# Pacing of the HGRN value reloads on the SP queue, and the waits in front of them

A Trainium2 kernel in raw Bass, reviewed for correctness before it was run.

## The reference

~~~python
import math
import jax
import jax.numpy as jnp
from jax import lax
import numpy as np
D_MODEL = 1024
BATCH = 1
SEQ = 1024
DEPTH = 1
N_META = 16
RMS_EPS = 1e-6
MASK_VALUE = -1e30
LB_FLOOR = 1e-30
S5_WIDTH = D_MODEL // 4
S5_GROUP_CH = 16
S5_GROUPS = S5_WIDTH // S5_GROUP_CH
S5_STATE = 64
S5_DT_MIN = 1e-3
S5_DT_MAX = 1e-1
HGRN_WIDTH = D_MODEL // 4
HGRN_HEADS = 4
HGRN_HEAD_DIM = HGRN_WIDTH // HGRN_HEADS
HGRN_CHUNK = 64
ATTN_WIDTH = D_MODEL // 2
ATTN_HEADS = 4
ATTN_V_DIM = ATTN_WIDTH // ATTN_HEADS
ATTN_QK_DIM = ATTN_V_DIM // 2
ATTN_BLOCK = 128
ROPE_THETA = 10000.0
MIX_WIDTH = S5_WIDTH + HGRN_WIDTH + ATTN_WIDTH
IN_SECTION_WIDTHS = (S5_WIDTH, HGRN_WIDTH, HGRN_WIDTH, HGRN_WIDTH, HGRN_WIDTH, ATTN_WIDTH, ATTN_WIDTH, ATTN_WIDTH)
IN_WIDTH = sum(IN_SECTION_WIDTHS)
MOE_GROUPS = 4
MOE_EXPERTS_PER_GROUP = 4
MOE_EXPERTS = MOE_GROUPS * MOE_EXPERTS_PER_GROUP
MOE_TOP_K = 2
MOE_FF = 512
kernel_name = 'hymba_s5_hgrn2_diffattn_hmoe'
def rms_norm(x, gain):
    xf = x.astype(jnp.float32)
    y = xf * lax.rsqrt(jnp.mean(xf * xf, axis=-1, keepdims=True) + RMS_EPS)
    return (y * gain.astype(jnp.float32)).astype(x.dtype)
def rotary_tables(length):
    inv_freq = 1.0 / (ROPE_THETA ** (jnp.arange(0, ATTN_QK_DIM, 2, dtype=jnp.float32) / ATTN_QK_DIM))
    ang = jnp.arange(length, dtype=jnp.float32)[:, None] * inv_freq[None, :]
    ang = jnp.concatenate([ang, ang], axis=-1)
    return jnp.cos(ang), jnp.sin(ang)
def apply_rope(t, cos, sin):
    tf = t.astype(jnp.float32)
    t1, t2 = jnp.split(tf, 2, axis=-1)
    rot = jnp.concatenate([-t2, t1], axis=-1)
    c = cos[:, None, None, :]
    s = sin[:, None, None, :]
    return (tf * c + rot * s).astype(t.dtype)
def _cmul(ar, ai, br, bi):
    return ar * br - ai * bi, ar * bi + ai * br
def s5_mixer(u, lam_re, lam_im, log_dt, b_re, b_im, c_re, c_im, d_skip, w_glu):
    f32 = jnp.float32
    bsz, length, _ = u.shape
    uf = u.astype(f32).reshape(bsz, length, S5_GROUPS, S5_GROUP_CH)
    lr = lam_re.astype(f32)
    li = lam_im.astype(f32)
    dt = jnp.exp(log_dt.astype(f32))[:, None]
    mag = jnp.exp(lr * dt)
    abar_r = mag * jnp.cos(li * dt)
    abar_i = mag * jnp.sin(li * dt)
    den = lr * lr + li * li
    zr = abar_r - 1.0
    zi = abar_i
    fr = (zr * lr + zi * li) / den
    fi = (zi * lr - zr * li) / den
    bb_r, bb_i = _cmul(fr[..., None], fi[..., None], b_re.astype(f32), b_im.astype(f32))
    xr = jnp.einsum('blgc,gnc->blgn', uf, bb_r)
    xi = jnp.einsum('blgc,gnc->blgn', uf, bb_i)
    ar = jnp.broadcast_to(abar_r[None, None], (1, length, S5_GROUPS, S5_STATE))
    ai = jnp.broadcast_to(abar_i[None, None], (1, length, S5_GROUPS, S5_STATE))
    def combine(e1, e2):
        a1r, a1i, s1r, s1i = e1
        a2r, a2i, s2r, s2i = e2
        na_r, na_i = _cmul(a2r, a2i, a1r, a1i)
        ns_r, ns_i = _cmul(a2r, a2i, s1r, s1i)
        return na_r, na_i, ns_r + s2r, ns_i + s2i
    _, _, sr, si = lax.associative_scan(combine, (ar, ai, xr, xi), axis=1)
    y = jnp.einsum('blgn,gcn->blgc', sr, c_re.astype(f32)) - jnp.einsum('blgn,gcn->blgc', si, c_im.astype(f32))
    y = y.reshape(bsz, length, S5_WIDTH) + d_skip.astype(f32) * u.astype(f32)
    g = jax.nn.gelu(y)
    gl = g @ w_glu.astype(f32)
    out = gl[..., :S5_WIDTH] * jax.nn.sigmoid(gl[..., S5_WIDTH:])
    return out.astype(u.dtype)
def _gla_chunk(state, q, k, v, log_f):
    c = q.shape[2]
    cum = jnp.cumsum(log_f, axis=2)
    causal = jnp.tril(jnp.ones((c, c), dtype=bool))[None, None, :, :, None]
    rel = cum[:, :, :, None, :] - cum[:, :, None, :, :]
    decay = jnp.where(causal, jnp.exp(jnp.where(causal, rel, 0.0)), 0.0)
    scores = jnp.einsum('bhtd,bhsd,bhtsd->bhts', q, k, decay)
    out = jnp.einsum('bhts,bhsv->bhtv', scores, v) + jnp.einsum('bhtd,bhdv->bhtv', q * jnp.exp(cum), state)
    last = cum[:, :, -1:, :]
    new_state = jnp.exp(last[:, :, 0, :, None]) * state + jnp.einsum('bhsd,bhsv->bhdv', k * jnp.exp(last - cum), v)
    return new_state, out
def hgrn2_mixer(zq, zf, zi, zg, lower_bound, norm_g):
    f32 = jnp.float32
    bsz, length, _ = zq.shape
    def heads(t):
        return t.astype(f32).reshape(bsz, length, HGRN_HEADS, HGRN_HEAD_DIM).transpose(0, 2, 1, 3)
    q = jax.nn.silu(heads(zq))
    v = heads(zi)
    lb = lower_bound.astype(f32).reshape(1, HGRN_HEADS, 1, HGRN_HEAD_DIM)
    log_f = jnp.logaddexp(jnp.log(jnp.maximum(lb, LB_FLOOR)), jnp.log1p(-lb) + jax.nn.log_sigmoid(heads(zf)))
    k = -jnp.expm1(log_f)
    state0 = jnp.zeros((bsz, HGRN_HEADS, HGRN_HEAD_DIM, HGRN_HEAD_DIM), f32)
    state, o_meta = _gla_chunk(state0, q[:, :, :N_META], k[:, :, :N_META], v[:, :, :N_META], log_f[:, :, :N_META])
    n_chunks = (length - N_META) // HGRN_CHUNK
    def to_chunks(t):
        return t[:, :, N_META:].reshape(bsz, HGRN_HEADS, n_chunks, HGRN_CHUNK, -1).transpose(2, 0, 1, 3, 4)
    def step(s, xs):
        return _gla_chunk(s, *xs)
    _, o_rest = lax.scan(step, state, (to_chunks(q), to_chunks(k), to_chunks(v), to_chunks(log_f)))
    o_rest = o_rest.transpose(1, 2, 0, 3, 4).reshape(bsz, HGRN_HEADS, length - N_META, HGRN_HEAD_DIM)
    o = jnp.concatenate([o_meta, o_rest], axis=2).transpose(0, 2, 1, 3)
    o = rms_norm(o, norm_g).reshape(bsz, length, HGRN_WIDTH) * jax.nn.silu(zg.astype(f32))
    return o.astype(zq.dtype)
def diff_attention(zq, zk, zv, lq1, lk1, lq2, lk2, subln_g, lam_init, cos, sin):
    f32 = jnp.float32
    bsz, length, _ = zq.shape
    q = apply_rope(zq.reshape(bsz, length, ATTN_HEADS, 2, ATTN_QK_DIM), cos, sin)
    k = apply_rope(zk.reshape(bsz, length, ATTN_HEADS, 2, ATTN_QK_DIM), cos, sin)
    v = zv.reshape(bsz, length, ATTN_HEADS, ATTN_V_DIM)
    lam = (jnp.exp(jnp.sum(lq1.astype(f32) * lk1.astype(f32)))
           - jnp.exp(jnp.sum(lq2.astype(f32) * lk2.astype(f32))) + lam_init)
    scale = ATTN_QK_DIM ** -0.5
    bounds = [(0, N_META)] + [(s, s + ATTN_BLOCK) for s in range(N_META, length, ATTN_BLOCK)]
    outs = []
    for qs, qe in bounds:
        s = jnp.einsum('bqhcd,bkhcd->bhcqk', q[:, qs:qe], k[:, :qe]).astype(f32) * scale
        causal = jnp.arange(qe)[None, :] <= jnp.arange(qs, qe)[:, None]
        p = jax.nn.softmax(jnp.where(causal, s, MASK_VALUE), axis=-1)
        a = p[:, :, 0] - lam * p[:, :, 1]
        outs.append(jnp.einsum('bhqk,bkhv->bqhv', a.astype(v.dtype), v[:, :qe]))
    o = jnp.concatenate(outs, axis=1)
    o = rms_norm(o, subln_g) * (1.0 - lam_init)
    return o.reshape(bsz, length, ATTN_WIDTH)
def hier_moe(h, w_group, b_group, w_expert, b_expert, w_gate, w_up, w_down):
    f32 = jnp.float32
    bsz, length, d = h.shape
    t = h.reshape(-1, d)
    group_prob = jax.nn.softmax((t @ w_group).astype(f32) + b_group.astype(f32), axis=-1)
    gp, gi = lax.top_k(group_prob, 1)
    exp_logits = ((t @ w_expert).astype(f32) + b_expert.astype(f32)).reshape(-1, MOE_GROUPS, MOE_EXPERTS_PER_GROUP)
    in_group = jnp.einsum('tg,tge->te', jax.nn.one_hot(gi[:, 0], MOE_GROUPS, dtype=f32), exp_logits)
    ev, ei = lax.top_k(in_group, MOE_TOP_K)
    ew = jax.nn.softmax(ev, axis=-1) * gp
    expert_id = gi * MOE_EXPERTS_PER_GROUP + ei
    gates = jnp.einsum('tke,tk->te', jax.nn.one_hot(expert_id, MOE_EXPERTS, dtype=f32), ew).astype(t.dtype)
    y = jnp.zeros_like(t)
    for e in range(MOE_EXPERTS):
        he = jax.nn.silu(t @ w_gate[e]) * (t @ w_up[e])
        y = y + gates[:, e:e + 1] * (he @ w_down[e])
    return y.reshape(bsz, length, d)
def setup_inputs(seed: int = 0) -> dict:
    key = jax.random.key(seed)
    ks = jax.random.split(key, 32)
    f32 = jnp.float32
    def nrm(k, shape, scale):
        return scale * jax.random.normal(k, shape, f32)
    n_idx = jnp.arange(S5_STATE, dtype=f32)
    return {
        'x': nrm(ks[0], (BATCH, SEQ, D_MODEL), 1.0),
        'meta_tokens': nrm(ks[1], (N_META, D_MODEL), 1.0),
        'norm_mix_g': 1.0 + nrm(ks[2], (DEPTH, D_MODEL), 0.02),
        'w_in': nrm(ks[3], (DEPTH, D_MODEL, IN_WIDTH), D_MODEL ** -0.5),
        's5_lambda_re': -0.5 + nrm(ks[4], (DEPTH, S5_GROUPS, S5_STATE), 0.01),
        's5_lambda_im': math.pi * n_idx + nrm(ks[5], (DEPTH, S5_GROUPS, S5_STATE), 0.01),
        's5_log_dt': jax.random.uniform(ks[6], (DEPTH, S5_GROUPS), f32, math.log(S5_DT_MIN), math.log(S5_DT_MAX)),
        's5_b_re': nrm(ks[7], (DEPTH, S5_GROUPS, S5_STATE, S5_GROUP_CH), (2 * S5_GROUP_CH) ** -0.5),
        's5_b_im': nrm(ks[8], (DEPTH, S5_GROUPS, S5_STATE, S5_GROUP_CH), (2 * S5_GROUP_CH) ** -0.5),
        's5_c_re': nrm(ks[9], (DEPTH, S5_GROUPS, S5_GROUP_CH, S5_STATE), S5_STATE ** -0.5),
        's5_c_im': nrm(ks[10], (DEPTH, S5_GROUPS, S5_GROUP_CH, S5_STATE), S5_STATE ** -0.5),
        's5_d': nrm(ks[11], (DEPTH, S5_WIDTH), 1.0),
        's5_w_glu': nrm(ks[12], (DEPTH, S5_WIDTH, 2 * S5_WIDTH), S5_WIDTH ** -0.5),
        'hgrn_lower_bounds': nrm(ks[13], (DEPTH, HGRN_WIDTH), 0.1),
        'hgrn_norm_g': 1.0 + nrm(ks[14], (DEPTH, HGRN_HEAD_DIM), 0.02),
        'diff_lambda_q1': nrm(ks[15], (DEPTH, ATTN_QK_DIM), 0.1),
        'diff_lambda_k1': nrm(ks[16], (DEPTH, ATTN_QK_DIM), 0.1),
        'diff_lambda_q2': nrm(ks[17], (DEPTH, ATTN_QK_DIM), 0.1),
        'diff_lambda_k2': nrm(ks[18], (DEPTH, ATTN_QK_DIM), 0.1),
        'diff_subln_g': 1.0 + nrm(ks[19], (DEPTH, ATTN_V_DIM), 0.02),
        'w_out': nrm(ks[20], (DEPTH, MIX_WIDTH, D_MODEL), MIX_WIDTH ** -0.5),
        'norm_ffn_g': 1.0 + nrm(ks[21], (DEPTH, D_MODEL), 0.02),
        'moe_w_group': nrm(ks[22], (DEPTH, D_MODEL, MOE_GROUPS), D_MODEL ** -0.5),
        'moe_b_group': nrm(ks[23], (DEPTH, MOE_GROUPS), 0.01),
        'moe_w_expert': nrm(ks[24], (DEPTH, D_MODEL, MOE_EXPERTS), D_MODEL ** -0.5),
        'moe_b_expert': nrm(ks[25], (DEPTH, MOE_EXPERTS), 0.01),
        'moe_w_gate': nrm(ks[26], (DEPTH, MOE_EXPERTS, D_MODEL, MOE_FF), D_MODEL ** -0.5),
        'moe_w_up': nrm(ks[27], (DEPTH, MOE_EXPERTS, D_MODEL, MOE_FF), D_MODEL ** -0.5),
        'moe_w_down': nrm(ks[28], (DEPTH, MOE_EXPERTS, MOE_FF, D_MODEL), MOE_FF ** -0.5),
        'final_norm_g': 1.0 + nrm(ks[29], (D_MODEL,), 0.02),
    }
def reference(x, meta_tokens, norm_mix_g, w_in, s5_lambda_re, s5_lambda_im, s5_log_dt, s5_b_re, s5_b_im,
              s5_c_re, s5_c_im, s5_d, s5_w_glu, hgrn_lower_bounds, hgrn_norm_g, diff_lambda_q1, diff_lambda_k1,
              diff_lambda_q2, diff_lambda_k2, diff_subln_g, w_out, norm_ffn_g, moe_w_group, moe_b_group,
              moe_w_expert, moe_b_expert, moe_w_gate, moe_w_up, moe_w_down, final_norm_g):
    bsz = x.shape[0]
    meta = jnp.broadcast_to(meta_tokens.astype(x.dtype)[None], (bsz, N_META, D_MODEL))
    h = jnp.concatenate([meta, x], axis=1)
    length = h.shape[1]
    cos, sin = rotary_tables(length)
    lb_w = jax.nn.softmax(hgrn_lower_bounds.astype(jnp.float32), axis=0)
    lower_bounds = jnp.cumsum(lb_w, axis=0) - lb_w[0:1]
    split_points = [int(p) for p in np.cumsum(IN_SECTION_WIDTHS)[:-1]]
    for layer in range(DEPTH):
        lam_init = 0.8 - 0.6 * math.exp(-0.3 * layer)
        proj = rms_norm(h, norm_mix_g[layer]) @ w_in[layer]
        u, hq, hf, hi, hg, aq, ak, av = jnp.split(proj, split_points, axis=-1)
        y_ssm = s5_mixer(u, s5_lambda_re[layer], s5_lambda_im[layer], s5_log_dt[layer], s5_b_re[layer],
                         s5_b_im[layer], s5_c_re[layer], s5_c_im[layer], s5_d[layer], s5_w_glu[layer])
        y_rec = hgrn2_mixer(hq, hf, hi, hg, lower_bounds[layer], hgrn_norm_g[layer])
        y_att = diff_attention(aq, ak, av, diff_lambda_q1[layer], diff_lambda_k1[layer], diff_lambda_q2[layer],
                               diff_lambda_k2[layer], diff_subln_g[layer], lam_init, cos, sin)
        mixed = jnp.concatenate([y_ssm.astype(h.dtype), y_rec.astype(h.dtype), y_att.astype(h.dtype)], axis=-1)
        h = h + mixed @ w_out[layer]
        h = h + hier_moe(rms_norm(h, norm_ffn_g[layer]), moe_w_group[layer], moe_b_group[layer],
                         moe_w_expert[layer], moe_b_expert[layer], moe_w_gate[layer], moe_w_up[layer],
                         moe_w_down[layer])
    h = rms_norm(h, final_norm_g)
    return h[:, N_META:]
_drawn_inputs = setup_inputs
def setup_inputs(seed=0):
    import zlib
    import numpy as np
    out = dict(_drawn_inputs(seed))
    spreads = {}
    factors = {'s5_lambda_re': 200.0,
     's5_b_re': 11.08,
     's5_b_im': 87.32,
     's5_c_re': 86.992,
     's5_c_im': 11.365,
     'hgrn_norm_g': 27.262,
     'diff_lambda_k2': 2.683,
     'diff_subln_g': 13.961,
     'moe_b_group': 39.137,
     'moe_b_expert': 23.405,
     'final_norm_g': 25.076,
     's5_lambda_im': 2.748,
     's5_log_dt': 3.022,
     'norm_ffn_g': 6.267}
    for name, (base, spread) in spreads.items():
        noise = np.random.default_rng([zlib.crc32(name.encode()), seed]).standard_normal(out[name].shape)
        drawn = base * np.exp(spread * noise) if base else spread * noise
        out[name] = jnp.asarray(drawn.astype(out[name].dtype))
    for name, factor in factors.items():
        out[name] = (out[name] * factor).astype(out[name].dtype)
    return out
~~~

## The kernel before

This version passed the check below.

Parts that the change does not touch are left out, as marked.

~~~python
from contextlib import ExitStack
import numpy as np
import concourse.bass as bass
from concourse import mybir
F32 = mybir.dt.float32
F32R = mybir.dt.float32r
BF16 = mybir.dt.bfloat16
I32 = mybir.dt.int32
ACT = mybir.ActivationFunctionType
ALU = mybir.AluOpType
AX = mybir.AxisListType
P = 128
D = 1024
KD = D // P
META = 16
X = 1024
L = META + X
NT = X // P
EPS = 1e-6
S5_G, S5_C, S5_N = 16, 16, 64
S5_T = P // S5_C
S5_K = L // S5_T
S5_KM = META // S5_T
HC = 64
HL = 6
NH = 4
LAM_INIT = 0.8 - 0.6 * 1.0
SCALE = 64 ** -0.5
NG, NPG, NE, FF = 4, 4, 16, 512
SLOTS = X * 2
NB = (SLOTS + NE * (P - 1)) // P
LEAST = SLOTS // P
NB += NB % 2
C_ID, C_MASK, C_TRI, C_ONES, C_HM = 0, 128, 256, 384, 512
C_TOK, C_DESC4, C_128J, C_SG, C_IOTAB = 896, 912, 928, 936, 937
C_COS = 976
C_SIN = C_COS + L
C_END = C_SIN + L
P_GMIX, P_S5, P_D, P_LB, P_LAM = 0, 8, 56, 58, 60
P_B1, P_B2, P_C1, P_C2 = 64, 64 + 256, 64 + 512, 64 + 768
P_END = 64 + 1024
MEM = 48432
HALF_W = 4 * 256
O_X = 9 * 1024 + 4 * L + 2 * X
RING = 4
O_C = 9 * 1024 + 8 * L + 6 * X
SPLIT = 5 * D + RING * 2 * D
# ... lines 48 to 83 left out
def build(nc, a, out):
    ctx = ExitStack()
    with ctx:
        def sem(name):
            return ctx.enter_context(nc.semaphore(name))
        con = ctx.enter_context(nc.sbuf_tensor("con", [P, C_END], F32))
        par = ctx.enter_context(nc.sbuf_tensor("par", [P, P_END], F32))
        sml = ctx.enter_context(nc.sbuf_tensor("sml", [P, 604], F32))
        with (nc.sbuf_tensor("below_split", [P, NT * D], F32), nc.sbuf_tensor("split", [P, SPLIT], F32R) as split_tensor,
              nc.sbuf_tensor("below_weights", [P, O_C - NT * D - SPLIT], F32),
              nc.sbuf_tensor("weights", [P, 2 * 3 * D * FF // P], F32) as weights_tensor):
            split, weights = split_tensor, weights_tensor
        with (nc.sbuf_tensor("below_x", [P, O_X], F32), nc.sbuf_tensor("xsplit", [P, 2 * KD * L], F32R) as xsplit_tensor,
              nc.sbuf_tensor("wsplit", [P, 8 * HALF_W], F32R) as wsplit_tensor):
            xsplit, wsplit = xsplit_tensor, wsplit_tensor
        mem = ctx.enter_context(nc.sbuf_tensor("mem", [P, MEM], F32))
        ps = ctx.enter_context(nc.psum_tensor("ps", [P, 8, 512], F32))
        def view(off, *shape):
            n = int(np.prod(shape))
            v = mem[:, off:off + n]
            if len(shape) == 2:
                v = v.rearrange("p (a b) -> p a b", a=shape[0])
            if len(shape) == 3:
                v = v.rearrange("p (a b c) -> p a b c", a=shape[0], b=shape[1])
            return v
# ... lines 109 to 117 left out
        V = view(oV, 9, 1024)
        AK, HF, AQ, HQ = view(oAK, 4, L), view(oHF, 2, L), view(oAQ, 4, X), view(oHQ, 2, X)
        UP = view(oU, 2, S5_T, S5_K)
        XHI, XLO = (xsplit[:, i * KD * L:(i + 1) * KD * L].rearrange("p (k t) -> p k t", k=KD) for i in range(2))
# ... lines 122 to 125 left out
        WHI, WLO = ([wsplit[:, o * HALF_W:(o + 1) * HALF_W].rearrange("p (k n) -> p k n", k=4) for o in os_]
                    for os_ in ((0, 1, 2, 6), (3, 4, 5, 7)))
        RAW = [view(oRAW + r * HALF_W, 4, 256) for r in (0, 1, 2, 4)]
        ST = [view(oST + 384 * i, 384) for i in range(4)]
        SW = [view(o, 384) for o in (oV + 8288, oV + 8288 + 384, MEM - 384)]
        XN = view(oV, 9, 1024)
        JUNK, GAIN = view(oFIRST + 1024, 1024), view(oFIRST, 1024)
        SSQ, VAR, SD, RSTD = (sml[:, i * 9:i * 9 + 9] for i in range(4))
        params_loaded = sem("params_loaded")
        x_loaded = [sem(f"x_loaded{i}") for i in range(6)]
        XG_OF = (0, 1, 2, 3, 3, 4, 4, 5, 5)
# ... lines 137 to 142 left out
        rope_stored = [sem(f"rope_stored{i}") for i in range(4)]
        v_turned, v_copied, akq_loaded = sem("v_turned"), sem("v_copied"), sem("akq_loaded")
        dve_chain, act_chain, pool_chain = sem("dve_chain"), sem("act_chain"), sem("pool_chain")
        SECT = [("u", 0, 0), ("hq", 256, 0), ("hf", 512, 0), ("aq", 1280, 0), ("aq", 1536, 2), ("ak", 1792, 0), ("ak", 2048, 2),
                ("v", 768, 0), ("v", 1024, 256), ("v", 2304, 512), ("v", 2560, 768)]
        NS = len(SECT)
        CH = [(0, META + 2 * P), (META + 2 * P, META + 5 * P), (META + 5 * P, L)]
        jobs = [(0, m, c) for c in range(3) for m in range(2)] + [(s, m, c) for s in range(1, NS) for m in range(2) for c in range(3)]
        NJ = len(jobs)
        def kind_of(n):
            return SECT[jobs[n][0]][0]
        STAGED = [n for n in range(NJ) if kind_of(n) in ("aq", "ak", "v")]
        TURNS = [n for n in STAGED if kind_of(n) != "v"]
        NR = len(TURNS)
        NV = len(STAGED) - NR
# ... lines 158 to 164 left out
        aq_d = nc.dram_tensor("aq_d", (4, P, X), F32, kind="Internal").ap()
        ak_d = nc.dram_tensor("ak_d", (4, P, L), F32, kind="Internal").ap()
# ... lines 167 to 196 left out
        def sp_project(sp):
            for t in range(9):
                if t < 3:
                    src = a["meta_tokens"] if t == 0 else a["x"][P * (t - 1):P * t, :]
                    sp.dma_start(XN[0:rows(t), t, :], src).then_inc(x_loaded[t], 16)
                elif t % 2:
                    sp.dma_start(XN[:, t:t + 2, :], a["x"][P * (t - 1):P * (t + 1), :].rearrange("(t p) d -> p t d", p=P)).then_inc(x_loaded[XG_OF[t]], 16)
# ... lines 204 to 249 left out
        def sp_rope_store(sp, r):
            lo, hi = span(TURNS[r])
            s, m, c = jobs[TURNS[r]]
            m += SECT[s][2]
            dst = aq_d[m][:, lo - META:hi - META] if SECT[s][0] == "aq" else ak_d[m][:, lo:hi]
            sp.wait_ge(roped, r + 1)
            sp.dma_start(dst, ST[r % 4][:, 0:hi - lo]).then_inc(rope_stored[r % 4], 16)
        def act_higher(act, h):
            i = slot_of(h)
            act.wait_ge(raw_loaded[i], 16 * sum(slot_of(x) == i for x in range(h + 1)))
            nc.scalar.copy(WHI[i], RAW[i]).then_inc(whi_ready, 1)
        def act_project(act, link):
            for t in range(10):
                if t < 9:
                    R = rows(t)
# ... lines 265 to 306 left out
        def act_v_copies(act, g):
# ... lines 308 to 311 left out
            for c in range(3):
                q = STAGED.index(3 * g + c)
                act.wait_ge(v_turned, q - NR + 1)
                b = ps[:, 6 + q % 2, :]
                if c == 0:
# ... lines 317 to 321 left out
        def evacuate(act, n):
# ... lines 323 to 333 left out
            else:
# ... lines 335 to 337 left out
                elif q >= 4:
                    act.wait_ge(v_turned, q - 4 - NR + 1)
                ins = nc.scalar.copy(ST[q % 4][:, 0:hi - lo], b)
            ins.then_inc(proj_evac, 1)
        def dve_norm(dve, link, t):
            R = rows(t)
# ... lines 344 to 379 left out
        def pe_turn_x(pe, t):
            R = rows(t)
# ... lines 382 to 407 left out
        def pe_project(pe):
# ... lines 409 to 427 left out
            for c in range(3):
                pe_turn_v(pe, len(STAGED) - 3 + c)
        X_AT = {(7, 6): 0, (8, 5): 1, (8, 7): 2, (11, 6): 3, (12, 5): 4, (12, 7): 5}
        Y_AT = {(9, 6): 0, (9, 7): 1, (13, 6): 2, (13, 7): 3}
# ... lines 432 to 452 left out
        def pe_turn_v(pe, q):
# ... lines 454 to 463 left out
            for i, (lo, w) in enumerate(pieces):
                mm = nc.tensor.transpose(b[0:w, P * i:P * i + P], ST[q % 4][:, lo:lo + w], ident)
            mm.then_inc(v_turned, 1)
        def dve_rope(dve, link, r):
            tt, stt = nc.vector.tensor_tensor, nc.vector.scalar_tensor_tensor
# ... lines 469 to 480 left out
        def take(*shape):
            nonlocal oS
            v = view(oS, *shape)
            oS += int(np.prod(shape))
            return v
        WIN = [take(S5_G, P), take(S5_G, P)]
        L1 = take(S5_G, S5_T + 1, S5_C)
        UC, UI, MJ, PR, PI, SPR, SPI = (take(S5_T + 1, S5_G) for _ in range(7))
        BX2 = mem[:, oS:oS + 2 * S5_G * S5_C]
        BB, BX = take(S5_G, S5_C), take(S5_G, S5_C)
        q = [take(S5_G) for _ in range(14)]
        SNI, SN = take(2, S5_G), take(2, S5_G)
        assert oS <= MEM
        TO = view(oU, S5_G, P)
        TA, TB = view(oV, 2080), view(oV + 2080, 2080)
        G3 = TA[:, 0:2048].rearrange("p (g s c) -> p g s c", g=S5_G, s=S5_T)
        H3 = TB[:, 0:2048].rearrange("p (g s c) -> p g s c", g=S5_G, s=S5_T)
        GW = [view(oV + 4160 + i * S5_G * P, S5_G, P) for i in range(2)]
        GA, GB = (v.rearrange("p g (s c) -> p g s c", s=S5_T) for v in GW)
        HS = TA[0:S5_C, 0:2048].rearrange("p (g n) -> p g n", g=S5_G)
        NE0 = 32
        EC, ES = (par[:, P_B1 + i * 512:P_B1 + i * 512 + 512].rearrange("p (g k) -> p g k", k=NE0) for i in range(2))
        GH = S5_G // 2
        US = view(oV + 2080, S5_G, S5_K)
        L2 = view(oV + 4160, S5_G, S5_T, S5_C)
        COS, SIN = (view(oV + 4160 + 2048 + i * GH * S5_K, GH, S5_K) for i in range(2))
        XR, YO = view(oV, GH, S5_K), view(oV + GH * S5_K, GH, P)
        XTMP = mem[:, oV:oV + GH * S5_K]
        MIX = [view(oU, 2, X), HQ, AQ]
        def mix(k):
            return MIX[0][:, k, :] if k < 2 else MIX[1][:, k - 2, :] if k < 4 else MIX[2][:, k - 4, :]
        up_d = nc.dram_tensor("up_d", (2 * P, S5_T, S5_K), F32, kind="Internal").ap()
        y_d = nc.dram_tensor("y_d", (2 * P, S5_T, P), F32, kind="Internal").ap()
# ... lines 514 to 521 left out
        UNITS = [(0, 3), (3, 6), (6, 8), (8, 11), (11, 14), (14, 16)]
# ... lines 523 to 526 left out
        def sp_s5_us(sp):
            sp.wait_ge(up_stored, 32)
            sp.wait_ge(l_ready, 1)
            src = up_d.rearrange("(g c) s k -> s c g k", c=S5_C)
            for s in range(S5_T):
                sp.dma_start(US[S5_C * s:S5_C * (s + 1)], src[s]).then_inc(us_loaded, 16)
        def sp_s5_toeplitz(sp):
            sp.wait_ge(pool_filled, 1)
# ... lines 535 to 537 left out
        def sp_s5_y(sp, half):
            sp.wait_ge(y_copied, 2 * half + 2)
            dst = y_d.rearrange("(g c) t k -> t c g k", c=S5_C)
            for t in range(S5_T):
                sp.dma_start(dst[t][:, GH * half:GH * half + GH], YO[S5_C * t:S5_C * (t + 1)]).then_inc(y_stored, 16)
            if half:
                for m in range(2):
# ... lines 545 to 565 left out
        def dve_s5_phasors(dve, link):
# ... lines 567 to 573 left out
            MAGIC = 12582912.0
# ... lines 575 to 600 left out
            def cmul(oc, os_, ac, as_, bc, bs, shape):
                n = int(np.prod(shape[1:]))
                pa, pb = TA[:, 0:n], TA[:, 1040:1040 + n]
                if len(shape) == 3:
                    pa, pb = (v.rearrange("p (a b) -> p a b", a=shape[1]) for v in (pa, pb))
                link(tt(pa, ac, bc, ALU.mult))
# ... lines 607 to 670 left out
        def dve_s5_base(dve, link):
# ... lines 672 to 687 left out
            m = 1
            while m < NE0 - 1:
                angles(link, EC, ES, m, min(m, NE0 - 1 - m), BX2[:, 0:256], BX2[:, 256:512])
                m *= 2
# ... lines 692 to 700 left out
        def angles(link, cs, sn, m, n_new, ta, tb):
            tt = nc.vector.tensor_tensor
            G = cs.shape[1]
# ... lines 704 to 716 left out
            lo, hi = UNITS[u]
            h = slice(lo % GH, lo % GH + hi - lo)
            w = (hi - lo) * S5_K
            dve.wait_ge(x_done, u + 1)
            a0, a1 = (ps[:, 6 + i, 0:w].rearrange("p (g k) -> p g k", k=S5_K) for i in range(2))
            link(tt(XR[:, h], a0, COS[:, h], ALU.mult))
            link(tt(a1, a1, SIN[:, h], ALU.mult))
            tt(XR[:, h], XR[:, h], a1, ALU.add).then_inc(x_turned, 1)
        def dve_s5_states(dve, link, half):
            tt = nc.vector.tensor_tensor
            dve.wait_ge(x_turned, 3 * half + 3)
            for g in range(GH):
                ins = nc.vector.tensor_tensor_scan(XR[:, g], MJ[:, 8, GH * half + g:GH * half + g + 1].to_broadcast([P, S5_K]), XR[:, g], 0.0,
                                                   ALU.mult, ALU.add)
            link(ins)
            tt(COS, COS, XR, ALU.mult).then_inc(w_ready, 1)
            tt(SIN, SIN, XR, ALU.mult).then_inc(w_ready, 1)
        def stt_neg(x, y):
            return nc.vector.scalar_tensor_tensor(x, x, -1.0, y, ALU.mult, ALU.subtract)
        def pe_s5_prep(pe, r):
            if r >= 2:
                pe.wait_ge(prep_copied, r - 1)
            if r < 8:
                pe.wait_ge(g_ready, r // 4 + 1)
            else:
                pe.wait_ge(l_ready, 1)
            for j in range(4):
                g = 4 * (r % 4) + j
                o = ps[:, 6 + r % 2, j * P:(j + 1) * P]
                if r < 8:
                    mm = nc.tensor.transpose(o, GW[r // 4][:, g], ident)
                else:
                    mm = nc.tensor.matmul(o[0:S5_C], BB[:, g], L1[:, g, 0:S5_T].rearrange("p t c -> p (t c)"), start=True, stop=True)
            mm.then_inc(prep_done, 1)
        def pe_s5_x(pe, u, now):
            lo, hi = UNITS[u]
            banks_read(pe, now)
            if u == 0:
                pe.wait_ge(us_loaded, 16 * S5_T)
                pe.wait_ge(prep_copied, 12)
            for g in range(lo, hi):
                for w in range(2):
                    mm = nc.tensor.matmul(ps[:, 6 + w, (g - lo) * S5_K:(g - lo + 1) * S5_K], WIN[w][:, g], US[:, g], start=True, stop=True)
            mm.then_inc(x_done, 1)
        def pe_s5_y(pe, b, now):
            banks_read(pe, now)
            pe.wait_ge(to_loaded, 16 * S5_T)
            pe.wait_ge(w_ready, 2 * (b // 2) + 2)
            for g in range(4 * b, 4 * b + 4):
                o = ps[:, 6 + b % 2, (g % 4) * P:(g % 4 + 1) * P]
                nc.tensor.matmul(o, TO[:, g], US[:, g, S5_KM:], start=True, stop=False)
                nc.tensor.matmul(o, L1[:, g, 1:].rearrange("p t c -> p (t c)"), COS[:, g % GH, S5_KM - 1:S5_K - 1], start=False, stop=False)
                mm = nc.tensor.matmul(o, L2[:, g].rearrange("p t c -> p (t c)"), SIN[:, g % GH, S5_KM - 1:S5_K - 1], start=False, stop=True)
            mm.then_inc(y_done, 1)
        CU = HF
        KK = KT_ = view(MEM - 2 * L, 2, L)
        ZT, RM = view(oS5, 2, L), view(oS5 + 2 * L, L)
        NLV = HL + 2
        NK = HL - 1
        DE = view(oS5, 3, 512)
        KE0, QE0 = view(oS5 + 3 * 512, NK, 256), view(oS5 + 3 * L, HL, 512)
        assert 3 * 512 + NK * 256 <= 3 * L and oS5 + 3 * L + HL * 512 <= MEM - 2 * L
        KP = con[:, C_COS:C_END].rearrange("p (a t) -> p a t", a=2)
        KT, KE1 = view(oAK, 2, 9 * P).rearrange("p a (t d) -> p a t d", t=9), view(oAK + 2 * 9 * P, NK, 256)
        assert 2 * 9 * P + NK * 256 <= 4 * L
        oS = oC
        QC, QE1, OH, SH = take(2, X), take(HL, 512), take(NT, 256), [take(X // HC, HC) for _ in range(2)]
        PB = [[take(4, P) for _ in range(2)] for _ in range(2)]
        VP = [view(oAQ, 2, 8 * 256), take(2, 8 * 256)]
        VP = [v.rearrange("p g (c v) -> p g c v", c=8) for v in VP]
        assert oS <= oS5
        QE, KE = (QE0, QE1), (KE0, KE1)
        QF = QE0.rearrange("p a b -> p (a b)")
        YT = QF[:, 0:2048].rearrange("p (m t k) -> p m t k", m=2, t=S5_T)
        WGLU = QF[:, 2048:3072].rearrange("p (k n) -> p k n", k=2)
        GT = [KE0.rearrange("p a b -> p (a b)")[:, 0:X], SH[0].rearrange("p a b -> p (a b)")]
        SGM = [HF[:, 0, 0:X], KK[:, 0, 0:X]]
        OSQ = [KP[:, hp, 0:X].rearrange("p (t c) -> p t c", t=NT) for hp in range(2)]
        GN, GS = sml[:, 40:104], sml[:, 104:232]
        LBD, LBE, LBW, LBV, LBF, LFL, OML, L1P, LC0 = (sml[:, 240 + 2 * i:242 + 2 * i] for i in range(9))
        DEC = [sml[:, 260 + 17 * i:277 + 17 * i] for i in range(2)]
        OMS, ORS = ([sml[:, o + 16 * i:o + 16 * i + 16] for i in range(2)] for o in (296, 328))
        MHALF, SQ1 = sml[:, 360:376], sml[:, 376:377]
        lb_dve, lb_act = sem("lb_dve"), sem("lb_act")
        silu_ready = sem("silu_ready")
        logs_ready, gaps_ready = sem("logs_ready"), sem("gaps_ready")
        cum_ready, qdec_ready, kd_ready, kdec_ready, qc_ready, kp_ready = (
            sem(n) for n in ("cum_ready", "qdec_ready", "kd_ready", "kdec_ready", "qc_ready", "kp_ready"))
        kt_turned, kt_copied, u_done, state_ready = sem("kt_turned"), sem("kt_copied"), sem("u_done"), sem("state_ready")
        d_ready, e_ready, qe_done, ke_done = sem("d_ready"), sem("e_ready"), sem("qe_done"), sem("ke_done")
        vp_loaded = [sem("vp_loaded0"), sem("vp_loaded1")]
        sc_done, p_ready, o_done, o_copied = sem("sc_done"), sem("p_ready"), sem("o_done"), sem("o_copied")
        osq_ready, oms_ready, ors_ready, oh_ready, ot_done, hgrn_done = (
            sem(n) for n in ("osq_ready", "oms_ready", "ors_ready", "oh_ready", "ot_done", "hgrn_done"))
        LN2_64 = float(64 * np.log(2.0))
        v_d = nc.dram_tensor("v_d", (X, 256), F32, kind="Internal").ap()
        LEVELS = [5, 4, 3, 2, 1, 0, "even", "odd"]
        def sp_store_v(sp):
            sp.wait_ge(v_copied, 6)
            for half in range(2):
                dst = v_d[512 * half:512 * half + 512].rearrange("(s t c) v -> c s t v", t=4, c=2)
                for c in range(2):
                    sp.dma_start(dst[c], V[64 * c:64 * c + 64, 1 + 4 * half:5 + 4 * half, 0:256]).then_inc(y_stored, 16)
        def sp_turned_v(sp, half):
            rows_ = v_d[512 * half:512 * half + 512].rearrange("(s c) v -> s c v", c=8)
            for q_, lv in enumerate(LEVELS):
                dst = VP[half][32 * (q_ % 4):32 * (q_ % 4) + 32, q_ // 4]
                if lv in ("even", "odd", 0):
                    sp.dma_start(dst, rows_[int(lv == "odd")::2]).then_inc(vp_loaded[half], 16)
                    continue
                h = 1 << lv
                if h >= 8:
                    for n in range(32 // h):
                        sp.dma_start(dst[n * h:n * h + h], rows_[2 * h * n:2 * h * n + h]).then_inc(vp_loaded[half], 16)
                else:
                    for i in range(h):
                        sp.dma_start(dst[i::h], rows_[i::2 * h]).then_inc(vp_loaded[half], 16)
        NVP = 3 + 1 + 2 + 4 + 4 + 2
        def sp_hgrn(sp):
            sp.wait_ge(params_loaded, 64)
            sp.dma_start(GS, a["subln_g"].to_broadcast([P, P])).then_inc(params_loaded, 16)
            sp.wait_ge(proj_done, NJ)
            sp.wait_ge(v_turned, NV)
            sp.wait_ge(y_stored, 32 * S5_T + 64)
            sp_turned_v(sp, 0)
            sp.wait_ge(u_done, 2)
            sp_turned_v(sp, 1)
            sp.wait_ge(sc_done, 12)
            sp.dma_start(WGLU, a["w_glu"].rearrange("(k p) n -> p k n", p=P)).then_inc(late_loaded, 16)
            sp.wait_ge(y_stored, 32 * S5_T)
            for m in range(2):
                sp.dma_start(YT[:, m], y_d[m * P:(m + 1) * P]).then_inc(y_loaded, 16)
            for i in range(4):
                sp.wait_ge(rope_stored[i], 16 * NR // 4)
            sp.wait_ge(o_done, 12)
            sp.dma_start(AQ, aq_d.rearrange("m p t -> p m t")).then_inc(akq_loaded, 16)
            sp.wait_ge(sc_done, 16)
            sp.dma_start(AK, ak_d.rearrange("m p t -> p m t")).then_inc(akq_loaded, 16)
        def pool_hgrn(pool, link):
            pool.wait_ge(proj_done, NJ)
            nc.gpsimd.memset(QE1, 0.0).then_inc(pool_filled, 1)
            link(nc.gpsimd.memset(MHALF, -0.5))
            pool.wait_ge(oms_ready, 1)
            nc.gpsimd.tensor_tensor(ORS[0], OMS[0], MHALF, ALU.pow).then_inc(ors_ready, 1)
        def act_gates(act, link, step):
            f = nc.scalar.activation
            if step == 0:
                act.wait_ge(lb_dve, 1)
                f(LBE, LBD, ACT.Exp).then_inc(lb_act, 1)
                act.wait_ge(y_done, 4)
                act.wait_ge(proj_evac, 18)
                link(f(ZT, HF, ACT.Abs))
                link(f(ZT, ZT, ACT.Exp, scale=-1.0))
                f(ZT, ZT, ACT.Ln, bias=1.0).then_inc(logs_ready, 1)
                act.wait_ge(lb_dve, 2)
                f(LFL, LBF, ACT.Ln, scale=float(2.0 ** 64)).then_inc(lb_act, 1)
                f(L1P, OML, ACT.Ln).then_inc(lb_act, 1)
            elif step == 1:
                act.wait_ge(gaps_ready, 1)
                f(KT_, KT_, ACT.Exp).then_inc(logs_ready, 1)
            else:
                act.wait_ge(gaps_ready, 2)
                link(f(ZT, ZT, ACT.Abs))
                link(f(ZT, ZT, ACT.Exp, scale=-1.0))
                f(ZT, ZT, ACT.Ln, bias=1.0).then_inc(logs_ready, 1)
        def act_decays(act):
            f = nc.scalar.activation
            for hp in range(2):
                act.wait_ge(kd_ready, hp + 1)
                f(KP[:, hp], KP[:, hp], ACT.Exp).then_inc(kdec_ready, 1)
                f(DEC[hp][:, 0:1], CU[:, hp, META - 1:META], ACT.Exp)
                f(DEC[hp][:, 1:17], CU[:, hp, META + HC - 1::HC], ACT.Exp).then_inc(kdec_ready, 1)
        def act_level(act, u, lv):
            act.wait_ge(d_ready, 6 * u + lv + 1)
            de = DE[:, lv % 3] if lv else DE[:, 0, 1::2]
            nc.scalar.activation(de, de, ACT.Exp).then_inc(e_ready, 1)
        def act_hgrn(act, link):
            f = nc.scalar.activation
            act.wait_ge(proj_done, NJ)
            for hp in range(2):
                for b in range(3):
                    act.wait_ge(kt_turned, 3 * hp + b + 1)
                    if b == 0:
                        ins = nc.scalar.copy(KT[0:META, hp, 0], ps[0:META, 4 + hp, 0:P])
                    else:
                        ins = nc.scalar.copy(KT[:, hp, 4 * b - 3:4 * b + 1], ps[:, 2 * hp + b - 1, :].rearrange("p (t c) -> p t c", t=4))
                    ins.then_inc(kt_copied, 1)
                for lv in range(2 * hp, 2 * hp + 2):
                    act_level(act, 1, lv)
            for hp in range(2):
                f(QC[:, hp], CU[:, hp, META:], ACT.Exp).then_inc(qdec_ready, 1)
            for u, lo in ((1, 4), (2, 0)):
                for lv in range(lo, HL):
                    act_level(act, u, lv)
            for lv in range(3):
                act_level(act, 3, lv)
            act_outputs(act, 0)
            for lv in range(3, HL):
                act_level(act, 3, lv)
            act_turned_outputs(act, 0)
            for m in range(2):
                act.wait_ge(yu_ready, m + 1)
                f(GT[m], YT[:, m].rearrange("p t k -> p (t k)"), ACT.Gelu_apprx_tanh).then_inc(gelu_ready, 1)
            for m in range(2):
                for h in range(2):
                    act.wait_ge(glu_done, 2 * m + h + 1)
                    f(SGM[m][:, 512 * h:512 * h + 512], ps[:, 6 + h, :], ACT.Sigmoid).then_inc(glu_gate, 1)
            act_outputs(act, 1)
        def act_outputs(act, hp):
            for h in range(2):
                act.wait_ge(o_done, 8 * hp + 7 + h)
                nc.scalar.copy(OH[:, :, P * hp + 64 * h:P * hp + 64 * h + 64], ps[:, 4 + h, :].rearrange("p (t v) -> p t v", t=NT)).then_inc(o_copied, 1)
            act.wait_ge(o_copied, 2 * hp + 2)
            nc.scalar.activation(OSQ[hp], OH[:, :, P * hp:P * hp + P], ACT.Square).then_inc(osq_ready, 1)
            if hp:
                nc.scalar.activation(SQ1, con[:, C_ONES:C_ONES + 1], ACT.Sqrt)
                act.wait_ge(oms_ready, 2)
                nc.scalar.activation(ORS[1], OMS[1], ACT.Sqrt).then_inc(ors_ready, 1)
        def act_turned_outputs(act, hp):
            for h in range(2):
                act.wait_ge(ot_done, 2 * hp + h + 1)
                nc.scalar.copy(mix(2 + hp)[:, 512 * h:512 * h + 512], ps[:, 6 + h, :]).then_inc(hgrn_done, 1)
        def dve_hgrn_bounds(dve, link):
            tt, ts = nc.vector.tensor_tensor, nc.vector.tensor_scalar
            lb = par[:, P_LB:P_LB + 2]
            tt(LBD, lb, lb, ALU.subtract).then_inc(lb_dve, 1)
            dve.wait_ge(lb_act, 1)
            link(nc.vector.reciprocal(LBW, LBE))
# ... lines 945 to 1055 left out
        LEVEL_STEPS = [("gaps", 0), ("gaps", 1), ("gaps", 2), ("queries", 0), ("queries", 1), ("gaps", 3), ("keys", 1), ("queries", 2),
                       ("gaps", 4), ("keys", 2), ("queries", 3), ("gaps", 5), ("keys", 3), ("queries", 4), ("keys", 4), ("queries", 5),
                       ("keys", 5)]
        NSTEPS = len(LEVEL_STEPS)
# ... lines 1060 to 1119 left out
        def pe_hgrn(pe):
            pe.wait_ge(proj_evac, NJ)
            pe.wait_ge(v_copied, NV)
            pe_turn_keys(pe, 0)
            pe_turn_keys(pe, 1)
# ... lines 1125 to 1162 left out
        def scores(pe, j):
# ... lines 1164 to 1169 left out
            for q_, lv in enumerate(LEVELS):
                for i in range(2):
                    for c in range(2):
                        ch = 4 * (j % 2) + 2 * i + c
                        t0 = 512 * half + 64 * ch
                        for h in range(2):
                            R = slice(64 * h, 64 * h + 64)
                            if lv in ("even", "odd", 0):
                                k0 = META + t0 + (lv == "odd")
                                ke = KK[R, hp, k0:k0 + 63:2]
                            else:
                                ke = KE[u % 2][R, lv - 1, 32 * ch:32 * ch + 32]
                            qe = HQ[R, hp, t0:t0 + 64] if lv in ("even", "odd") else QE[u % 2][R, lv, 64 * ch:64 * ch + 64]
                            g = 2 * i + c
                            mm = nc.tensor.matmul(ps[32 * (q_ % 4):32 * (q_ % 4) + 32, 2 * (j % 2) + h, P * g + 64 * (q_ // 4):P * g + 64 * (q_ // 4) + 64],
# ... lines 1185 to 1187 left out
        def outputs(pe, j):
            u = j // 2
            hp, half = u // 2, u % 2
            if j == 0:
                pe.wait_ge(vp_loaded[0], 16 * NVP)
            if j == 2:
                pe.wait_ge(vp_loaded[1], 16 * NVP)
            if j % 4 == 0:
                pe.wait_ge(state_ready, hp + 1)
# ... lines 1197 to 1199 left out
            for h in range(2):
                R = slice(64 * h, 64 * h + 64)
# ... lines 1202 to 1214 left out
        PR_ = [take(2, L) for _ in range(2)]
        AT = [take(9, P) for _ in range(2)]
        OA = take(2, 512)
        OSQA = take(512)
        assert oS <= oC + 2 * KD * FF
        oS = oC + 2 * KD * FF
        WO = take(KD, 1024)
        XN2, H1R, XT2 = take(2, D), take(2, D), take(2, KD, P)
        GF, WRT, LGR = take(D), take(KD, 32), take(NT, 20)
        RPART, FOLD = take(P), take(32)
        assert oS <= MEM
        MASKB, IDENTB = (con[:, C_MASK + 64 * i:C_MASK + 64 * i + 64].bitcast(BF16) for i in range(2))
        PRD, LAME, NLAM, GS8 = sml[:, 380:382], sml[:, 382:384], sml[:, 384:385], sml[:, 104:232]
        NMX, SUM, R0, R1, RW = (sml[:, 390 + 4 * i:394 + 4 * i] for i in range(5))
        ASS, HALF, ARS = sml[:, 412:416], sml[:, 416:420], sml[:, 420:424]
        SS2, VA2, SD2, RS2 = (sml[:, 8 * i:8 * i + 8] for i in range(4))
        BR = sml[:, 430:450]
        H1 = view(oV, NT, D)
        xn_d = nc.dram_tensor("xn_d", (X, D), F32, kind="Internal").ap()
        h1_d = nc.dram_tensor("h1_d", (X + P, D), F32, kind="Internal").ap()
# ... lines 1235 to 1243 left out
        NJOB = 4 * NT
        NSTEP = NJOB + 9
# ... lines 1246 to 1261 left out
        def sp_attention(sp):
# ... lines 1263 to 1272 left out
            for p in range(NT):
                rows_ = slice(P * tile_of(p), P * tile_of(p) + P)
                if p == NT - 1:
                    sp.wait_ge(ring_free, mix_at[NT - 1])
                    for i, w in enumerate(("w_gate", "w_up")):
                        sp.dma_start(WGU[:, 0:KD, i], a[w][0].rearrange("(k p) n -> p k n", p=P)).then_inc(first_loaded, 16)
                sp.wait_ge(h1_ready, p + 1)
                sp.dma_start(h1_d[rows_, :], H1R[:, p % 2]).then_inc(h1_stored[p % 2], 16)
                sp.wait_ge(xn2_ready, p + 1)
                sp.dma_start(xn_d[rows_, :], XN2[:, p % 2]).then_inc(xn2_stored[p % 2], 16)
                if p + 2 < NT:
                    sp.wait_ge(h1_stored[p % 2], 16 * (p // 2 + 1))
# ... lines 1285 to 1345 left out
        def dve_combine(dve, link, j):
# ... lines 1347 to 1354 left out
            A = PR_[j % 2]
# ... lines 1356 to 1377 left out
        def act_attention(act, link):
# ... lines 1379 to 1381 left out
            for n in range(NSTEP):
                if n < NJOB:
                    nk = keys_of(n)
                    while r < len(ring) and ring[r][0] == "t" and step_of(*ring[r][:2]) <= n:
                        act_ring(act, link, r)
                        r += 1
                    for c in range(2):
# ... lines 1389 to 1395 left out
                        if n == 0 and c == 0:
                            act.wait_ge(lam_sum, 1)
                            f(LAME, ps[:, 7, 0:2], ACT.Exp).then_inc(lame_ready, 1)
                while r < len(ring) and step_of(*ring[r][:2]) <= n:
                    act_ring(act, link, r)
                    r += 1
                if 10 <= n < 10 + NJOB and n % 4 == 2:
                    act_square(act, (n - 10) // 4)
            assert r == len(ring)
        def act_square(act, p):
            act.wait_ge(h1_ready, p + 1)
# ... lines 1407 to 1410 left out
        def act_ring(act, link, r):
# ... lines 1412 to 1415 left out
            if kind == "t":
                x = [v for v in g if v != "meta"]
                ins = None
                if x:
                    ins = nc.scalar.copy(AT[n % 2][:, x[0]:x[-1] + 1], b[:, 0:P * len(x)].rearrange("p (k q) -> p k q", q=P))
                if "meta" in g:
                    ins = nc.scalar.copy(AT[n % 2][0:META, 8], b[0:META, P * len(x):P * len(x) + P])
                ins.then_inc(ring_free, 1)
            elif kind == "o":
# ... lines 1425 to 1436 left out
            elif kind == "x":
                nc.scalar.copy(XT2[:, n % 2, g[0]:g[-1] + 1], b[:, 0:P * len(g)].rearrange("p (k q) -> p k q", q=P)).then_inc(ring_free, 1)
            elif kind == "r":
                nc.scalar.copy(RPART, b[:, 0:P]).then_inc(ring_free, 1)
            else:
                nc.scalar.copy(LGR[:, tile_of(n)], b[:, 0:20]).then_inc(ring_free, 1)
        def pe_attention(pe):
# ... lines 1444 to 1454 left out
            for n in range(NSTEP):
                if 0 < n < NJOB:
                    pe_logits(pe, n)
                while r < len(ring) and step_of(*ring[r][:2]) <= n:
                    pe_ring(pe, r)
                    r += 1
                if n >= 6 and (n - 6) // 4 < NT:
                    pe_out_quarter(pe, (n - 6) // 4, (n - 6) % 4)
        def pe_logits(pe, n):
# ... lines 1464 to 1471 left out
            for k in range(0, hi, 512):
                s, e = max(k, lo), min(k + 512, hi)
                for c in range(2):
                    R = slice(64 * c, 64 * c + 64)
# ... lines 1476 to 1479 left out
        def pe_ring(pe, r):
# ... lines 1481 to 1484 left out
            if kind == "t":
                pe.wait_ge(a_ready, n + 1)
                A = PR_[n % 2][:, 0]
# ... lines 1488 to 1532 left out
        LG = take(NT, 20)
        GM, GX, GS_, GP = take(NT), take(NT, 4), take(NT), take(NT)
        OHG, VAL, MX = take(NT, 4), take(NT, 4), take(NT)
        IG, M1, O1, M2, O2, E2 = take(NT, 4), take(NT), take(NT, 4), take(NT), take(NT, 4), take(NT)
        EXO = take(NT, 4, 4)
        OK1, OK2 = take(NT, NE), take(NT, NE)
        RK, CNT, BLK, BASE, BCMP = take(NT, NE), take(NE), take(NE), take(NE), take(NE, 8)
        SLF, BLKF, REM, HOT = take(2, NT), take(2, NT), take(2, NT), take(2 * NT, NB)
        HOTR = take(NT, P).rearrange("p a b -> p (a b)").bitcast(BF16).rearrange("p (n r) -> p n r", r=P)
        HOTB = take(2 * NT, NB).rearrange("p a b -> p (a b)").bitcast(BF16).rearrange("p (n i b) -> p n i b", i=2, b=NB)
        OKB = take(NT, NE // 2).rearrange("p a b -> p (a b)").bitcast(BF16).rearrange("p (t e) -> p t e", t=NT)
        BEFORE, ALL = (take(P // 2).bitcast(BF16) for _ in range(2))
        HOTW = take(2 * NT, 2 * NB).rearrange("p a b -> p (a b)").bitcast(BF16).rearrange("p (n i b) -> p n i b", i=4, b=NB)
        WPART = take(3, NT).rearrange("p a b -> p (a b)").bitcast(BF16).rearrange("p (i n) -> p i n", i=3)
        WREST, IXT, FREE = take(2 * NT), take(NB), take(NB)
        CB, ECMP, EBF, IXF = take(NE), take(NB, NE), take(NB), take(NB)
        NEW, OLD, RUN, PRV, BUF, NHALF, NPR = take(NB), take(NB), take(NB), take(NB), take(NB), take(1), take(1)
        PCMP = take(NB // 2)
        assert oS <= NT * D
        IOTAP = ps[:, 2, 0:P]
        W12 = sml[:, 460:476].rearrange("p (k t) -> p k t", k=2)
        IOTAS, WS, SIX, TOKF = sml[:, 136:264], sml[:, 264:296], sml[:, 296:328].bitcast(I32), sml[:, 40:72]
# ... lines 1555 to 1589 left out
        def dve_route(dve, link):
# ... lines 1591 to 1603 left out
            link(nc.vector.tensor_copy(ALL, con[:, C_ONES:C_ONES + P]))
            dve.wait_ge(ring_free, len(ring))
            link(tt(LG, LGR, RS2.unsqueeze(2).to_broadcast([P, NT, 20]), ALU.mult))
            link(tt(LG, LG, BR.unsqueeze(1).to_broadcast([P, NT, 20]), ALU.add))
# ... lines 1608 to 1633 left out
            MAGIC = 12582912.0
# ... lines 1635 to 1720 left out
        WGU = weights[:, 0:4 * KD * FF].rearrange("p (k i n) -> p k i n", i=2, n=FF)
        WDN = weights[:, 4 * KD * FF:].rearrange("p (k n) -> p k n", n=D)
# ... lines 1723 to 1728 left out
        XH, XL = (take_split(2 * D).rearrange("p (b k q) -> p b k q", b=2, k=KD) for _ in range(2))
        HH, HLO = (take_split(FF).rearrange("p (k q) -> p k q", k=FF // P) for _ in range(2))
        WH, WL = ([take_split(D) for _ in range(RING)] for _ in range(2))
        SG, HE = take(FF), take(FF)
        XG = con[:, C_COS:C_COS + 2 * D].rearrange("p (b n) -> p b n", b=2)
        YE = par[:, P_B1:P_END]
        assert oS <= oC
        GFN = view(oC, D)
        NOUT = 3
        OUTB = view(oC + D, NOUT, D)
        OHT = xsplit[:, oC + 6 * D - O_X:oC + 8 * D - O_X].rearrange("p (b t q) -> p b t q", b=2, q=P)
        SQF = view(oC + 8 * D, D)
# ... lines 1741 to 1752 left out
        def raw(kind, k, q):
            if isinstance(q, int):
                return WGU[:, q * KD + k].rearrange("p i n -> p (i n)")
            if kind == "gu":
# ... lines 1757 to 1761 left out
        def gu_used(b):
            return USED0 + KD if isinstance(b, int) and b == 0 else 12 * b + (USED0 + KD - FF // P)
        def down_used(b, last_block):
            return 12 * b + (USED0 + KD + FF // P + (0 if last_block else KD))
# ... lines 1766 to 2048 left out
        def sp_final(sp, pairs):
# ... lines 2050 to 2056 left out
            for i in range(NOUT):
                sp.wait_ge(out_stored[i], 16 * len(range(i, NT, NOUT)))
        def pe_final(pe, pairs):
            def terms(t, k):
# ... lines 2061 to 2169 left out
def kernel(**inputs):
# ... lines 2171 to 2174 left out
    a = {k[3:]: nc.dram_tensor(k, v.shape, mybir.dt.from_np(v.dtype), kind="ExternalInput").ap() for k, v in arrays.items()}
    out = nc.dram_tensor("out", (X, D), F32, kind="ExternalOutput").ap()
# ... lines 2177 to 2180 left out
~~~

## The change

The reloads of the reordered HGRN values from `v_d` into `VP[half]` are issued in a paced way, so that at most 48 partition rows are on their way at once instead of all sixteen transfers together. A small helper `load` keeps the list of row counts already issued. Before each new transfer it waits on `vp_loaded[half]` until enough earlier ones have landed. The wait for `v_turned` in `sp_hgrn` is dropped, since the reload needs only the finished projection and the stored values, so the first half can start earlier.

~~~diff
--- before.py
+++ after.py
@@ -818,26 +818,35 @@
                 for c in range(2):
                     sp.dma_start(dst[c], V[64 * c:64 * c + 64, 1 + 4 * half:5 + 4 * half, 0:256]).then_inc(y_stored, 16)
         def sp_turned_v(sp, half):
             rows_ = v_d[512 * half:512 * half + 512].rearrange("(s c) v -> s c v", c=8)
+            issued = []
+            def load(dst, src, n_rows):
+                under_way, landed = n_rows, len(issued)
+                while landed and under_way + issued[landed - 1] <= 48:
+                    under_way += issued[landed - 1]
+                    landed -= 1
+                if landed:
+                    sp.wait_ge(vp_loaded[half], 16 * landed)
+                sp.dma_start(dst, src).then_inc(vp_loaded[half], 16)
+                issued.append(n_rows)
             for q_, lv in enumerate(LEVELS):
                 dst = VP[half][32 * (q_ % 4):32 * (q_ % 4) + 32, q_ // 4]
                 if lv in ("even", "odd", 0):
-                    sp.dma_start(dst, rows_[int(lv == "odd")::2]).then_inc(vp_loaded[half], 16)
+                    load(dst, rows_[int(lv == "odd")::2], 32)
                     continue
                 h = 1 << lv
                 if h >= 8:
                     for n in range(32 // h):
-                        sp.dma_start(dst[n * h:n * h + h], rows_[2 * h * n:2 * h * n + h]).then_inc(vp_loaded[half], 16)
+                        load(dst[n * h:n * h + h], rows_[2 * h * n:2 * h * n + h], h)
                 else:
                     for i in range(h):
-                        sp.dma_start(dst[i::h], rows_[i::2 * h]).then_inc(vp_loaded[half], 16)
+                        load(dst[i::h], rows_[i::2 * h], 32 // h)
         NVP = 3 + 1 + 2 + 4 + 4 + 2
         def sp_hgrn(sp):
             sp.wait_ge(params_loaded, 64)
             sp.dma_start(GS, a["subln_g"].to_broadcast([P, P])).then_inc(params_loaded, 16)
             sp.wait_ge(proj_done, NJ)
-            sp.wait_ge(v_turned, NV)
             sp.wait_ge(y_stored, 32 * S5_T + 64)
             sp_turned_v(sp, 0)
             sp.wait_ge(u_done, 2)
             sp_turned_v(sp, 1)
~~~

## The check

The check is the build for the chip, then a run in the instruction-level simulator with its race detector on. The run must end, and the outputs must be finite and agree with the reference within bounds. The ways it can end:

A. it passes
B. a data race: two accesses to the same memory (SBUF, PSUM or DRAM) that nothing orders, a PSUM bank conflict among them
C. a semaphore race: a wait that different increments can meet, or an increment or clear that is not ordered with a wait and can change what the wait sees
D. deadlock or hang: instructions wait on each other for ever, whether the build finds the cycle, the simulator stops, or the run times out
E. NaN or inf turns up in an output or on the way
F. wrong values: finite, but they differ from the reference by more than the check allows
G. a read of memory that was never written or still holds another tile's data, or an access out of bounds
H. the build refuses the kernel: no space, an operand or instruction that the hardware rules do not allow, or a check of the builder such as low-precision accumulation
I. the chip stops the program with an error

## The review, before the run

**Counts.** `LEVELS` gives transfers of 32; 16, 16; 8 ×4; 8 ×4; 16, 16; 32, 32, 32 rows. That is 1+2+4+4+2+3 = 16 = `NVP`. Every `load` increments by 16, so the PE's `pe.wait_ge(vp_loaded[0], 16 * NVP)` (and the one for half 1) still waits for the full 256. No consumer reads `VP` on a partial count. The row counts passed to `load` match the slices: 32 for `rows_[..::2]`, `h` for blocks, `32 // h` for strided ones.

**Dropped `v_turned` wait.** `VP[0]` lies on `oAQ`. AQ and AK are staged through DRAM, and the sizes `O_X` and `O_C` put them under the split activations `XHI`/`XLO`. The PE reads those only in projection jobs, and `sp.wait_ge(proj_done, NJ)` still covers them; the pool's `memset(QE1, 0.0)` relies on the same wait. The value transposes read `ST` and write PSUM, and their copies go to `V`; neither should be under `VP[0]`. `VP[1]` may overlap `ST`, but it is loaded after `u_done` reaches 2. The PE increments that in `pe_hgrn`, after the last `pe_turn_v` in its program and after `pe.wait_ge(v_copied, NV)`. The offsets are in lines not shown, so a small doubt stays.

**`v_d`.** `sp_store_v` waits for `v_copied` 6, the six jobs of the first value section. `y_stored` collects 2·8·16 = 256 from `sp_s5_y` and 64 from `sp_store_v`. The wait for `32 * S5_T + 64` = 320 is the full total, so the read of `v_d` is ordered.

**Deadlock.** The new waits ask only for increments of transfers SP has already issued, and `landed` never exceeds `len(issued)`. The PE and ACT need nothing from SP to let those transfers finish. No cycle.

**Values.** Destinations and sources are unchanged, and the pacing alters only time. If the run reaches its end, the numbers are those of the version before.

**The paced semaphore (least trust).** All sixteen transfers of a half share `vp_loaded[half]`, and the helper now waits on counts below the number in flight:

- #0 (32 rows) and #1 (16 rows, 48 in all) go without a wait.
- #2 (16 rows): 16+16 = 32 fits, adding 32 gives 64. So `landed` is 1 and SP executes `wait_ge(vp_loaded[half], 16)` with #0 and #1 both in flight. It means "#0 has landed", but #1 finishing first, or eight engines of each, also makes 16.
- #3 and #4 wait for 16 again, with more transfers outstanding.
- #5 (8 rows): 8+8+8+16 = 40, adding 16 gives 56. So it waits for 32 while #1 to #4 may all be in flight.

Nothing orders the completions. The Trainium skill's page "DMA: Bandwidth & Descriptors" says completion is not FIFO per issuing engine and asks for one semaphore per in-flight slot. It also says that an HWDGE transfer on k engines has 16−k of its count written at once. An 8-row transfer with k = 8 would then give 8 immediately, so #0 plus the free halves of #3 and #4 can reach 32 with #1 not landed.

No data depends on these waits, so they cannot corrupt a result. But they are waits that different increments can satisfy, which is what a semaphore check in a race detector looks for. The rest of the kernel avoids the pattern: `x_loaded` has six semaphores, `rope_stored` four, `raw_loaded` one per slot, `h1_stored` two. The shared `us_loaded` and `to_loaded` are waited on at their totals. The first such wait comes at the third load of half 0. The change passes only if the detector treats transfers from one issuing queue as finishing in order.

**Build rules.** The waits and transfers are of kinds already used, and no tile or shape is new.

Chances: A 0.27, B 0.05, C 0.63, D 0.02, E 0.005, F 0.01, G 0.005, H 0.005, I 0.005.

Forecast: C

## The result

The version failed with a semaphore race.

~~~text
SemaphoreRace: SP (I-352) waits for semaphore $179 vp_loaded0 >= 16, which can be met by SP (I-349) (incremented it to 16) and also by SP (I-350) (incremented it to 32): on hardware the wait may pass after either.
~~~

## The repair

A later version passed the same check. Against the failing version:

~~~diff
--- before.py
+++ after.py
@@ -805,49 +805,44 @@
         kt_turned, kt_copied, u_done, state_ready = sem("kt_turned"), sem("kt_copied"), sem("u_done"), sem("state_ready")
         d_ready, e_ready, qe_done, ke_done = sem("d_ready"), sem("e_ready"), sem("qe_done"), sem("ke_done")
         vp_loaded = [sem("vp_loaded0"), sem("vp_loaded1")]
         sc_done, p_ready, o_done, o_copied = sem("sc_done"), sem("p_ready"), sem("o_done"), sem("o_copied")
         osq_ready, oms_ready, ors_ready, oh_ready, ot_done, hgrn_done = (
             sem(n) for n in ("osq_ready", "oms_ready", "ors_ready", "oh_ready", "ot_done", "hgrn_done"))
         LN2_64 = float(64 * np.log(2.0))
         v_d = nc.dram_tensor("v_d", (X, 256), F32, kind="Internal").ap()
         LEVELS = [5, 4, 3, 2, 1, 0, "even", "odd"]
+        VP_LOADS = [1, 2, 4, 4, 2, 1, 1, 1]
         def sp_store_v(sp):
             sp.wait_ge(v_copied, 6)
             for half in range(2):
                 dst = v_d[512 * half:512 * half + 512].rearrange("(s t c) v -> c s t v", t=4, c=2)
                 for c in range(2):
                     sp.dma_start(dst[c], V[64 * c:64 * c + 64, 1 + 4 * half:5 + 4 * half, 0:256]).then_inc(y_stored, 16)
         def sp_turned_v(sp, half):
             rows_ = v_d[512 * half:512 * half + 512].rearrange("(s c) v -> s c v", c=8)
-            issued = []
-            def load(dst, src, n_rows):
-                under_way, landed = n_rows, len(issued)
-                while landed and under_way + issued[landed - 1] <= 48:
-                    under_way += issued[landed - 1]
-                    landed -= 1
-                if landed:
-                    sp.wait_ge(vp_loaded[half], 16 * landed)
-                sp.dma_start(dst, src).then_inc(vp_loaded[half], 16)
-                issued.append(n_rows)
+            issued = 0
             for q_, lv in enumerate(LEVELS):
                 dst = VP[half][32 * (q_ % 4):32 * (q_ % 4) + 32, q_ // 4]
+                if q_ and q_ % 2 == 0:
+                    sp.wait_ge(vp_loaded[half], 16 * issued)
+                issued += VP_LOADS[q_]
                 if lv in ("even", "odd", 0):
-                    load(dst, rows_[int(lv == "odd")::2], 32)
+                    sp.dma_start(dst, rows_[int(lv == "odd")::2]).then_inc(vp_loaded[half], 16)
                     continue
                 h = 1 << lv
                 if h >= 8:
                     for n in range(32 // h):
-                        load(dst[n * h:n * h + h], rows_[2 * h * n:2 * h * n + h], h)
+                        sp.dma_start(dst[n * h:n * h + h], rows_[2 * h * n:2 * h * n + h]).then_inc(vp_loaded[half], 16)
                 else:
                     for i in range(h):
-                        load(dst[i::h], rows_[i::2 * h], 32 // h)
-        NVP = 3 + 1 + 2 + 4 + 4 + 2
+                        sp.dma_start(dst[i::h], rows_[i::2 * h]).then_inc(vp_loaded[half], 16)
+        NVP = sum(VP_LOADS)
         def sp_hgrn(sp):
             sp.wait_ge(params_loaded, 64)
             sp.dma_start(GS, a["subln_g"].to_broadcast([P, P])).then_inc(params_loaded, 16)
             sp.wait_ge(proj_done, NJ)
             sp.wait_ge(y_stored, 32 * S5_T + 64)
             sp_turned_v(sp, 0)
             sp.wait_ge(u_done, 2)
             sp_turned_v(sp, 1)
             sp.wait_ge(sc_done, 12)
~~~

## Which parts matter

Each of these was run through the same check:

- only the part of the repair at lines 814 to 814 (from `def sp_store_v(sp):`) of the failing version: failed with a semaphore race, as before
- the repair without its part at lines 822 to 835 (from `issued = []`) of the failing version: failed with a semaphore race, as before

## Why

**The fault.** All sixteen reloads of a half raise one semaphore, in `sp.dma_start(dst, src).then_inc(vp_loaded[half], 16)`. The helper then waits on that same semaphore for fewer increments than are outstanding: `sp.wait_ge(vp_loaded[half], 16 * landed)`. With `landed < len(issued)`, the helper means "the first `landed` loads are done". A shared count cannot say which loads it counted.

**The arithmetic.** The first loads carry 32, 16, 16, 8 and 8 rows, and the limit is 48.

- Load #0 (32 rows) finds `issued` empty. Load #1 (16 rows) gives 16 + 32 = 48, so it does not wait either. Both are now outstanding.
- Load #2 (16 rows): 16 + 16 = 32 fits, and adding 32 gives 64. `landed` is 1, so SP waits for 16.
- Load #3 (8 rows): 8 + 16 + 16 = 40 fits, and adding 32 gives 72. The wait is for 16 again.
- Load #4 (8 rows): 8 + 8 + 16 + 16 = 48 fits, and adding 32 gives 80. The wait is for 16 a third time.

At the first of these, 16 is reached by #0 or by #1, whichever finishes first. The message says this: `vp_loaded0 >= 16` "can be met by SP (I-349) (incremented it to 16) and also by SP (I-350) (incremented it to 32)". The two neighbouring numbers fit #0 and #1.

**What the repair does.** It drops the helper and waits only in front of `q_` = 2, 4 and 6, by `sp.wait_ge(vp_loaded[half], 16 * issued)`, where `issued` counts every load so far. From `VP_LOADS` the targets are 3 × 16 = 48, 11 × 16 = 176 and 14 × 16 = 224. The PE's wait takes the total, 256. Each target is the sum of all increments issued before the wait, so it is reached only when every one of them has landed. No order of completion gives another way to meet it.

This is a cure and not a silencing, because the condition now holds in any order. The bound is different, though: two levels of 32 rows go out between waits, so up to 64 rows of a half are outstanding instead of the intended 48.

**Which lines count.** The runs of parts agree.

- Adding only `VP_LOADS` still fails.
- The repair without the part from `issued = []` keeps the helper for the loads of levels 0, "even" and "odd" and turns the others into plain transfers. By the code, level 0 finds `issued` empty and does not wait; "even" then computes 32 + 32 = 64 and waits for 16 while many uncounted loads raise the same semaphore. That also fails with a semaphore race.

So the deciding part is the one that removes the helper and puts in the wait on the running total. It needs `VP_LOADS` to be defined. Replacing the `load` calls follows from dropping the helper, and `NVP = sum(VP_LOADS)` is still 16.

The dropped `sp.wait_ge(v_turned, NV)` has nothing to do with this failure: the repaired version passes without it.

**Not settled.** One semaphore per transfer in flight, which would keep the limit of 48, was not run. Nor was the version without any pacing and without the `v_turned` wait. Nothing shows why the loads need pacing at all.

## On a chip

The early wait would be real on a chip: the Trainium skill's page "DMA: Bandwidth & Descriptors" says completion is not FIFO per issuing engine, and that two transfers sharing a semaphore can fill each other's count. By the code no data would be wrong, since the waits only pace the issue of loads into separate destinations and the PE waits for `16 * NVP`; only the 48-row bound would fail to hold. No chip run is shown.

## The review in hindsight

The review named the right letter, the right semaphore and the right line. The deciding step was to run the helper with row counts: "`landed` is 1 and SP executes `wait_ge(vp_loaded[half], 16)` with #0 and #1 both in flight", followed by "#1 finishing first, or eight engines of each, also makes 16". It also kept apart two questions: whether a result depends on the wait (it does not), and whether the wait has a single meaning (it has none).

It kept 0.27 for a pass, on the chance that transfers of one issuing queue count as ordered. The message refutes that: both increments it names come from SP.

Its doubt about the dropped `v_turned` wait was left small for want of the offsets. The repaired version keeps that wait out and passes, which bears the judgement out for this check. No real flaw shows in the review.

## What to carry to other kernels

When a change adds flow control to DMAs that share a semaphore, compare each wait's target with the sum of all increments issued before it. If the target is smaller, check whether different transfers can meet it, even when all come from one issuing engine. The repair waits on the running total of every increment issued on that semaphore; the skill page asks for one semaphore per in-flight slot. A wait that protects no data is still checked.
